# A change to a kernel

A Trainium2 kernel in raw Bass. Each change is traced through the code before it is run; then its result is given, and at the end why.

## The inputs

From the reference program:

~~~python
D_MODEL = 1024
BATCH = 1
SEQ = 256
DEPTH = 2
MIX_WIDTH = D_MODEL
POOL_WIDTH = MIX_WIDTH // 2
POOL_WINDOWS = (2, 4, 8, 16)
N_POOL_GROUPS = len(POOL_WINDOWS)
POOL_GROUP = POOL_WIDTH // N_POOL_GROUPS
ATTN_WIDTH = MIX_WIDTH - POOL_WIDTH
HEAD_DIM = 64
N_HEADS = ATTN_WIDTH // HEAD_DIM
N_KV_HEADS = 2
GQA_GROUP = N_HEADS // N_KV_HEADS
WINDOW = 128
BLOCK = 128
Q_OFF = POOL_WIDTH
K_OFF = Q_OFF + N_HEADS * HEAD_DIM
V_OFF = K_OFF + N_KV_HEADS * HEAD_DIM
IN_WIDTH = V_OFF + N_KV_HEADS * HEAD_DIM
N_KEYS = 128
N_EXPERTS = N_KEYS * N_KEYS
PEER_HEADS = 8
PEER_TOPK = 16
D_KEY = 256
D_HALF = D_KEY // 2
PEER_CHUNK = 128
RMS_EPS = 1e-6
N_MOD = 6
GRID_W = 64
ROPE_THETA = 10000.0
EPS = 1e-6
NEG_INF = -1e30
Q_BLOCK = 128
MLA_HEADS = 4
MLA_Q_RANK = 192
MLA_KV_RANK = 128
MLA_NOPE_DIM = 64
MLA_ROPE_DIM = 32
MLA_V_DIM = 64
DIFF_HEADS = 4
DIFF_QK_DIM = 32
DIFF_V_DIM = 64
SWA_Q_HEADS = 4
SWA_KV_HEADS = 2
SWA_GROUP = SWA_Q_HEADS // SWA_KV_HEADS
SWA_HEAD_DIM = 64
def setup_inputs(seed=0):
    out = dict(first_inputs(seed))
    for name, value in second_inputs(seed + 1).items():
        if name != "x":
            out[name + "_2"] = value
    return out
def setup_inputs(seed=0):
    import zlib
    import numpy as np
    out = dict(_drawn_inputs(seed))
    spreads = {}
    factors = {'norm2_g': 3.08,
     'q_norm_g': 5.02,
     'k_norm_g': 4.904,
     'mla_q_norm_g_2': 6.429,
     'diff_lambda_q1_2': 3.85,
     'diff_lambda_k1_2': 4.184,
     'diff_lambda_q2_2': 5.688,
     'diff_lambda_k2_2': 8.0,
     'diff_subln_g_2': 2.725,
     'swa_sinks_2': 8.0,
     'attn_sinks': 5.49,
     'out_g_mla_2': 2.982}
    for name, (base, spread) in spreads.items():
        noise = np.random.default_rng([zlib.crc32(name.encode()), seed]).standard_normal(out[name].shape)
        drawn = base * np.exp(spread * noise) if base else spread * noise
        out[name] = __import__('jax').numpy.asarray(drawn.astype(out[name].dtype))
    for name, factor in factors.items():
        out[name] = (out[name] * factor).astype(out[name].dtype)
    return out
~~~

## The kernel

This version passes the check below. Parts that the changes do not touch are left out, as marked.

~~~python
import math
from contextlib import ExitStack
import numpy as np
import concourse.bass as bass
from concourse import mybir
F32 = mybir.dt.float32
I32 = mybir.dt.int32
U32 = mybir.dt.uint32
ALU = mybir.AluOpType
ACT = mybir.ActivationFunctionType
AX = mybir.AxisListType.X
L = 2
SLOTS = 12
SLOT = 2048
GSLOTS = list(range(8)) + [12]
WSLOTS = list(range(8, 12))
PAR = 3720
TINY = -3.0e38
EPS = 1e-6
C_ID, C_ND, C_ROPE, C_IOTA, C_END = 0, 128, 640, 1024, 1040
C_SM = C_ND
P1 = dict(n1=(0, 1024), n2=(1024, 1024), ps=(2048, 512), qg=(2560, 64), kg=(2624, 64), sink=(2688, 8), mg=(2696, 1024))
P2 = dict(n1=(0, 1024), n2=(1024, 1024), q=(2048, 192), kv=(2240, 128), lam=(2368, 128), sub=(2496, 64), sink=(2560, 4),
          oa=(2564, 256), oc=(2820, 256), od=(3076, 256))
X_CKV, X_KR, X_BQ, X_BV, X_SQ, X_SV, X_NV = 192, 320, 0, 512, 768, 1152, 1280
X_AT = dict(B0=0, B1=256, B2=512, C0=768, C1=1024, D2=1280)
# ... lines 27 to 37 stand in the diff
        self.n = 0
    def to(self, n):
        while self.n < n:
            self.n += 1
            yield True
class Tally:
    def __init__(self, make):
        self.make, self.sem, self.count, self.value, self.dry, self.newest = make, {}, {}, {}, True, {}
    def named(self, name):
        if name not in self.sem:
            self.sem[name] = self.make(name)
        return self.sem[name]
    def up(self, name, *idx):
        return self.add(1, name, *idx)
    def landed(self, name, *idx):
        return self.add(16, name, *idx)
    def add(self, by, name, *idx):
        sem = self.named(name)
        self.count[name] = self.count.get(name, 0) + by
        self.value[(name, *idx)] = self.count[name]
        self.newest[name[0:2]] = sem, self.count[name]
        return sem, by
    def at(self, name, *idx):
        sem = self.named(name)
        return sem, 1 if self.dry else self.value[(name, *idx)]
    def last(self, name):
        return self.named(name), self.count[name]
    def by(self, engine):
        return self.newest[engine + "."]
    def restart(self):
        self.count, self.dry, self.newest = {}, False, {}
class Line:
    def __init__(self, e):
        self.e, self.seen = e, {}
    def wait_ge(self, sem, value):
        if self.seen.get(id(sem), 0) < value:
            self.seen[id(sem)] = value
            self.e.wait_ge(sem, value)
class Dry:
    def op(self, *a, **k):
        return self
    wait_ge = then_inc = nop = dma_start = indirect_dma_start = matmul = transpose = activation = op
    memset = tensor_copy = tensor_tensor = tensor_scalar = scalar_tensor_tensor = tensor_tensor_reduce = op
    reciprocal = reduce_max = reduce_sum = max = max_index = match_replace = op
class Ring:
    def __init__(self, places, held=None):
        self.places, self.n, self.held, self.where = places, 0, dict(held or {}), {}
    def take(self, key, until):
        u = self.places[self.n % len(self.places)]
        self.n += 1
        freed, self.held[u], self.where[key] = self.held.get(u), until, u
        return u, freed
def bc(ap, shape):
# ... lines 91 to 106 left out
FIRST = dict(B0=2, B1=3)
CHUNK = dict(a=0, b=1, c=2, d=3)
EVAC = dict(B0="a", B1="v", B2="a", C0="a", C1="v", D0="a", D1="v", D2="a", b="v", a="a", c="a", d="v")
def build(nc, I, out):
    with ExitStack() as ctx:
# ... lines 112 to 189 left out
        def first_groups(l, t):
            out = []
            for hg in range(2):
                q = [qT[0:64, hg * 4 + i, 0:128] for i in range(4)]
                k = [kT[0:64, hg, :] for i in range(4)]
                out.append(Group(("m", l, t, hg), t, q, k,
                                 lambda i, kc, hg=hg: prj1[:, kc, 1152 + hg * 64:1152 + (hg + 1) * 64],
                                 (t + 1) * 128, 1.0, [("a.qkT", l, t, 0), ("v.qkT", l, t, 1), ("a.qkT", l, t, 2)],
# ... lines 198 to 215 left out
                out[f"w{t}"] = Group(
                    ("s", l, f"w{t}"), t, [WT[i // 2 * 64:i // 2 * 64 + 64, i % 2, s] for i in range(4)],
                    [WT[i // 2 * 64:i // 2 * 64 + 64, 2, :] for i in range(4)],
                    lambda i, kc: prj2[:, kc, X_SV + (i // 2) * 64:X_SV + (i // 2 + 1) * 64], 256, 1.0,
                    [(engine_of(u) + ".wT", l, u) for u in range(2)], 512, 0, vready=[(EVAC["C1"] + ".prj", l, "C1")],
                    biased=True, sink=par2("sink"))
                out[f"n{t}"] = Group(
                    ("s", l, f"n{t}"), t, [NT[i // 2 * 64:i // 2 * 64 + 64, i % 2, s] for i in range(4)],
                    [NT[i // 2 * 64:i // 2 * 64 + 64, 2 + i % 2, :] for i in range(4)],
                    lambda i, kc: prj2[:, kc, X_NV + i * 64:X_NV + (i + 1) * 64], 256, 1.0,
                    [(EVAC[n] + ".prj", l, n) for n in ("D0", "D1")], 768, 0, vready=[(EVAC["D2"] + ".prj", l, "D2")],
                    biased=True)
            for n, g in enumerate(ORDER):
                out[g].pair = 2 * (n % 2)
                out[g].before = out[ORDER[n - 2]] if n > 1 else None
            return [out[g] for g in ORDER]
        in_g, in_w, in_2, in_a, in_b, singles = None, None, None, None, None, None
        freed_by = {}
        def weights(ring, key):
            return slot(ring.where[key])
        def sp_program(e):
            sp = Line(e)
            def load(ring, key, src, n, until):
                u, freed = ring.take(key, until)
                if freed:
                    sp.wait_ge(*at(*freed))
                sp.e.dma_start(slot(u)[:, 0:n], src).then_inc(*landed(f"ld{u}", *key))
            def hold(ring, key, until):
                _, freed_by[key] = ring.take(key, until)
            def late():
                k = Clock()
                for i, (l, b) in enumerate(ADA[EARLY:]):
                    yield from k.to(LATE[i])
                    load(in_w, ("ada", l, b), I["wada"][l * 24 + b], 2048, ("pe.ada", l, b))
                    if b > 8:
                        sp.wait_ge(*at("v.part", 1, b - 1))
                    sp.e.dma_start(BIAS[0:1, :], I["bada"][1:2, b * 256:(b + 1) * 256]).then_inc(*landed("ld_bias", b))
            def pre(l, t):
                k = Clock()
                if (l, t) == (1, 0):
                    sp.wait_ge(*at("v.h2", 0, 1))
                    sp.e.dma_start(PARB[:, 1024:PAR], I["par1"][1, 1024:PAR].partition_broadcast(128)).then_inc(*landed("ld_par", 1))
                for i, j in enumerate(PROJ):
                    yield from k.to(WHEN["proj"] + 3 * i)
                    if (l, t) == (0, 0) and i == 0:
                        sp.wait_ge(*at("pe.ada", 0, 4))
                    load(in_w, ("win", l, t, j), I["win1"][l * 5 + j], 2048, ("pe.proj", l, t, j))
                    if (l, t) == (0, 0) and i == 2:
                        sp.e.dma_start(PARB[:, 1024:PAR], I["par1"][0, 1024:PAR].partition_broadcast(128)).then_inc(*landed("ld_par", 0))
                yield from k.to(WHEN["pool"])
                load(in_w, ("mg", l, t), I[f"mg{t}"], 512 * (t + 1), ("pe.pool", l, t))
                yield from k.to(WHEN["pw"])
                load(in_w, ("pw", l, t), I["poolw"][l], 512, ("pe.pw", l, t))
# ... lines 269 to 281 stand in the diff
            sp.e.dma_start(CST, I["cst"]).then_inc(*landed("ld_cst"))
            sp.e.dma_start(PARB[:, 32:80], I["cols"]).then_inc(*landed("ld_cols"))
            sp.wait_ge(*at("v.zero"))
            sp.e.dma_start(MOD[0:1, 2048:5120], I["bada"][0:1, 2048:5120]).then_inc(*landed("ld_mod", 0))
            sp.e.dma_start(G2[0:1, :], I["bada"][0:1, 5120:6144]).then_inc(*landed("ld_g2", 0))
            sp.e.dma_start(SKB, I["skT"][0]).then_inc(*landed("ld_sk", 0))
            def enter():
                sp.wait_ge(*at("v.h2", 1, 1))
                sp.wait_ge(*at("a.ada", 1, 23))
                sp.e.dma_start(PARB[:, 0:3332], I["par2"][0].partition_broadcast(128)).then_inc(*landed("ld_par2", 0))
                sp.wait_ge(*at("v.bias", "m", 1, 1, 1))
                sp.e.dma_start(CST[:, C_SM:C_SM + 512], I["sm"]).then_inc(*landed("ld_sm"))
                in_2.held.update(in_w.held)
                for i, u in enumerate(LAST):
                    in_2.held[u] = ("pe.vsum", 3, 128 - len(LAST) + i)
                load_A(0)
                sp.wait_ge(*at("v.dot", 3, 122))
                load_256(0, "B0")
                load_256(0, "B1")
                yield True
            def load_A(l):
                load(in_2, ("w2", l, "A0"), I["win2a"][l], 1536, ("pe.A", l, 1))
                load(in_2, ("w2", l, "A1"), I["win2b"][l], 1280, ("pe.A", l, 1))
            def load_256(l, name):
                j = ("B0", "B1", "B2", "C0", "C1", "D0", "D1", "D2").index(name)
                load(in_2, ("w2", l, name), I["win2"][l * 8 + j], 2048, ("pe.prj", l, name))
            def hold_map(l, g):
                hold(in_2, ("s", l, g), ("pe.pv", "s", l, g))
            drive(pre, head, nothing(), late(), lambda p, b: None, lambda p: None, enter)
            for l in range(L):
                if l > 0:
                    sp.wait_ge(*at("v.n2", l - 1, 1))
                    sp.e.dma_start(PARB[:, 0:3332], I["par2"][l].partition_broadcast(128)).then_inc(*landed("ld_par2", l))
                    load_A(l)
                    load_256(l, "B0")
                    load_256(l, "B1")
                load_256(l, "B2")
                load(in_2, ("wuq", l), I["wuq"][l], 768, ("pe.uq", l, 1))
                hold(in_2, ("ct", l), ("pe.ukv", l, 1))
                load(in_2, ("wukv", l), I["wukv"][l], 512, ("pe.ukv", l, 1))
                hold_map(l, "d0")
                load_256(l, "C0")
                hold_map(l, "d1")
                load_256(l, "C1")
                hold_map(l, "d2")
                load_256(l, "D0")
                hold_map(l, "d3")
                load_256(l, "D1")
                hold_map(l, "m0")
                load_256(l, "D2")
                for g in ("m1", "w0", "w1"):
                    hold_map(l, g)
                for t in range(2):
                    load(in_2, ("s", l, f"n{t}"), I["nab"][l * 2 + t], 1024, ("pe.pv", "s", l, f"n{t}"))
                    freed_by[("s", l, f"n{t}")] = None
                for s in SECTIONS:
                    load(in_2, ("wo", l, s), I["wout2"][l * 4 + CHUNK[s]], 2048, ("pe.out2", l, s, 1))
                for b in range(16):
                    load(in_2, ("wup", l, b), I["wup"][l * 16 + b], 2048, ("pe.up", l, b))
                    load(in_2, ("wdn", l, b), I["wdn"][l * 16 + b], 2048, ("pe.down", l, b, 1))
            sp.wait_ge(*at("v.n2", 1, 1))
            sp.e.dma_start(PARB[:, 0:1024], I["fing"].partition_broadcast(128)).then_inc(*landed("ld_fin"))
            for t in range(2):
                sp.wait_ge(*at("v.fin", t))
                sp.e.dma_start(out[t * 128:(t + 1) * 128, :], X[:, t, :]).then_inc(*landed("st_out", t))
            sp.wait_ge(*at("st_out", 1))
        def pool_program(e):
            pool = Line(e)
            for l, b in ADA[0:EARLY]:
                if (l, b) == (0, 8):
                    pool.wait_ge(*at("pe.proj", 0, 0, PROJ[0]))
                u, freed = in_g.take(("ada", l, b), ("pe.ada", l, b))
                if freed:
                    pool.wait_ge(*at(*freed))
                pool.e.dma_start(slot(u), I["wada"][l * 24 + b]).then_inc(*landed(f"ga{u}", "ada", l, b))
            for p, (l, t) in enumerate(TILES):
                for j in range(128):
                    if j % 16 == 0:
                        pool.wait_ge(*at("v.eid", l, t, j // 16))
                    u, freed = in_g.take(("uv", p, j), ("pe.vsum", p, j))
                    pool.wait_ge(*at(*freed))
                    pool.e.indirect_dma_start(
                        out=slot(u), out_offset=None, in_=I[f"uv{l}"],
                        in_offset=bass.IndirectOffsetOnAxis(ap=EID[:, t * 128 + j:t * 128 + j + 1], axis=0),
                    ).then_inc(*landed(f"ga{u}", p, j))
        def nothing():
            while True:
                yield True
        def drive(pre, head, early, late, experts, finish, enter):
            mixer = pre(0, 0)
            for k in range(WHEN["T0"] + 1):
                next(mixer)
            for _ in range(9):
                next(early)
            for k in range(WHEN["T0"] + 1, WHEN["end"] + 1):
                next(mixer, None)
                if k in range(18, 57, 3) or WHEN["n2"] <= k < WHEN["n2"] + 3:
                    next(early)
            h0, h1 = head(0, 0, 0), head(0, 0, 1)
            for k in range(WHEN["head"] + 1):
                next(h0, None)
                if k >= 10:
                    next(h1, None)
                if 8 <= k < 18:
                    next(early)
            live = [late, h1]
            for p, (l, t) in enumerate(TILES):
                for b in range(129):
                    if p > 0 and b == 2:
                        finish(p - 1)
                    experts(p, b)
                    if b % 16 == 1 and b < 96:
                        live.append(head(l, t, 2 + b // 16))
                    elif p == 3:
# ... lines 396 to 405 stand in the diff
        def pe_program(e):
            pe = Line(e)
            def mm(dst, a, b, start, stop):
                return pe.e.matmul(dst, a, b, start=start, stop=stop)
            def matvec(l, b, ring, banks):
                key = ("ada", l, b)
                u = ring.where[key]
                w = slot(u).rearrange("p (k n) -> p k n", k=8)
                bk, freed = banks.take(key, ("v.col" if b < 8 else "a.ada", l, b))
                if freed:
                    pe.wait_ge(*at(*freed))
                pe.wait_ge(*at("v.crep"))
                pe.wait_ge(*at(("ga%d" if ring is in_g else "ld%d") % u, *key))
                for k in range(8):
                    j = k % 4 * 32
                    p = mm(PS[j:j + 32, bk, 0:256], CREP[:, k, :], w[:, k, :], k < 4, k >= 4)
                p.then_inc(*up("pe.ada", l, b))
            def spread(l, b, banks):
                bk, R = banks.where[("ada", l, b)], ACC[:, b % 2, 0:256]
                pe.wait_ge(*at("a.part" if b < 8 else "v.part", l, b))
                if b < 8:
                    for c in range(2):
                        p = mm(PS[:, bk, 256 + c:257 + c], R[:, c * 128:(c + 1) * 128], ONES[:, 0:1], True, True)
                else:
                    p = mm(PS[:, bk, 256:512], ONES, R, True, True)
                p.then_inc(*up("pe.adb", l, b))
            def early():
                for blocks in (ADA[0:8], ADA[8:20], ADA[20:EARLY]):
                    for i, x in enumerate(blocks):
                        matvec(*x, in_g, in_a)
                        if i > 0:
                            spread(*blocks[i - 1], in_a)
                        yield True
                    spread(*blocks[-1], in_a)
                    yield True
            def late():
                k = Clock()
                todo = ADA[EARLY:]
                for i, x in enumerate(todo):
                    yield from k.to(LATE[i] + 1)
                    if x in BATCH:
                        pe.wait_ge(*at("v.bias", "m", *BATCH[x], 1))
                    matvec(*x, in_w, in_b)
                    if i > 0 and x not in BATCH:
                        spread(*todo[i - 1], in_b)
                    if i + 1 == len(todo) or todo[i + 1] in BATCH:
                        yield from k.to(LATE[i] + 3)
                        spread(*x, in_b)
            def transposes(l, t, which, h):
                pe.wait_ge(*at("ld_cst"))
                pe.wait_ge(*at(*h))
                for c4 in range(2):
# ... lines 458 to 467 left out
            def have(ring, key):
                pe.wait_ge(*at(f"ld{ring.where[key]}", *key))
                return weights(ring, key)
            def by_tokens(bk, t, w, width):
                wv = w[:, 0:8 * width].rearrange("p (k n) -> p k n", k=8)
                for k in range(8):
                    p = mm(PS[:, bk, 0:width], HT[:, k, t * 128:(t + 1) * 128], wv[:, k, :], k == 0, k == 7)
# ... lines 475 to 517 left out
            def pre(l, t):
                k = Clock()
                yield from k.to(WHEN["T0"])
                transposes(l, t, 0, ("v.h1", l, t))
                for i, j in enumerate(PROJ):
                    yield from k.to(WHEN["proj"] + 3 * i)
                    have_hT(l, t, 0)
                    w = have(in_w, ("win", l, t, j))
                    bk, freed = singles.take(("proj", l, t, j), (engine_of(i) + ".proj", l, t, j))
                    if freed:
                        pe.wait_ge(*at(*freed))
                    by_tokens(bk, t, w, 256).then_inc(*up("pe.proj", l, t, j))
                yield from k.to(WHEN["qkT"])
                pe.wait_ge(*at("v.qkn", l, t))
                heads = prj1[:, t, 512:1152].rearrange("p (i d) -> p i d", i=10)
                heads_T("qkT", "ava", [heads[:, i, :] for i in range(10)], 64, l, t)
                yield from k.to(WHEN["pool"])
                mg = have(in_w, ("mg", l, t))[:, 0:512 * (t + 1)].rearrange("p (a g s) -> p a g s", a=t + 1, g=4)
                bk, freed = singles.take(("plT", l, t), ("a.plT", l, t))
                pe.wait_ge(*at(*freed))
                for a in range(t + 1):
                    pe.wait_ge(*at("v.proj", l, a, 0))
                    pe.wait_ge(*at("a.proj", l, a, 1))
                for g in range(4):
                    for a in range(t + 1):
                        p = mm(PS[:, bk, g * 128:(g + 1) * 128], prj1[:, a, g * 128:(g + 1) * 128], mg[:, a, g, :], a == 0, a == t)
                p.then_inc(*up("pe.pool", l, t))
                yield from k.to(WHEN["pw"])
                pw = have(in_w, ("pw", l, t))
                bk, freed = singles.take(("pw", l, t), ("v.pw", l, t))
                pe.wait_ge(*at(*freed))
                pe.wait_ge(*at("a.plT", l, t))
                for g in range(4):
                    p = mm(PS[:, bk, g * 128:(g + 1) * 128], plT[:, g, :], pw[:, g * 128:(g + 1) * 128], True, True)
                p.then_inc(*up("pe.pw", l, t))
                g0, g1_ = first_groups(l, t)
                yield from k.to(WHEN["s0"])
                pe.wait_ge(*at("a.proj", l, t, 4))
                if l == 1:
                    pe.wait_ge(*at("a.ada", 1, 19 if t == 0 else 23))
                scores(g0)
                yield from k.to(WHEN["s1"])
                pe.wait_ge(*at("v.bias", *g0.key))
                scores(g1_)
                yield from k.to(WHEN["pT0"])
                P, PT0 = p_views(in_w, g0)
                p_transposes(g0, P)
                yield from k.to(WHEN["pT1"])
                P, PT1 = p_views(in_w, g1_)
                p_transposes(g1_, P)
                yield from k.to(WHEN["pv0"])
                values(g0, PT0)
                yield from k.to(WHEN["pv1"])
                values(g1_, PT1)
# ... lines 572 to 578 stand in the diff
                    if freed:
                        pe.wait_ge(*at(*freed))
                    by_tokens(bk, t, w, 256).then_inc(*up("pe.out", l, t, j))
                yield from k.to(WHEN["T2"])
                transposes(l, t, 2, ("v.h2", l, t))
            def head(l, t, h):
# ... lines 585 to 591 stand in the diff
                for i in range(2):
                    yield from k.to(2 * i)
                    for c in range(8):
                        p = mm(PS[:, 7, i * 128:(i + 1) * 128], wv[:, c, i * 128:(i + 1) * 128],
                               HT[:, c, t * 128:(t + 1) * 128], c == 0, c == 7)
                p.then_inc(*up("pe.q", l, t, h))
                yield from k.to(WHEN["sk"])
                pe.wait_ge(*at("ld_sk", l))
                pe.wait_ge(*at("a.half", l, t, h))
                for i in range(2):
                    p = mm(PS[:, 7, 256 + i * 128:384 + i * 128], HALF[:, h % 2, i, :], sk[:, i, :], True, True)
                p.then_inc(*up("pe.sk", l, t, h))
            def experts(p, b):
                if b == 0:
                    return
                j = b - 1
                if b == 1 and p == 0:
                    pe.wait_ge(*at("a.ada", 0, 23))
                    pe.wait_ge(*at("v.col", 1, 7))
                if b == 1 and p > 0:
                    pe.wait_ge(*at("v.xe", *TILES[p - 1]))
                pe.wait_ge(*at("a.diag", p, j))
                x = weights(in_g, ("uv", p, j))
                for hf in range(2):
                    m = mm(PS[:, hf, :], DG[:, (p * 128 + j) % 4, :], x[:, 1024 + hf * 512:1536 + hf * 512], j == 0, j == 127)
                m.then_inc(*up("pe.vsum", p, j))
            def project_A(l, t):
                have_hT(2 + l, t, 0)
                bk, freed = singles.take(("A", l, t), ("v.cn", l, t))
                if freed:
                    pe.wait_ge(*at(*freed))
                for name, o, n in (("A0", 0, 192), ("A1", 192, 160)):
                    w = have(in_2, ("w2", l, name))[:, 0:8 * n].rearrange("p (k n) -> p k n", k=8)
                    for k in range(8):
                        p = mm(PS[:, bk, o:o + n], HT[:, k, t * 128:(t + 1) * 128], w[:, k, :], k == 0, k == 7)
                p.then_inc(*up("pe.A", l, t))
            def enter():
                k = Clock()
                yield from k.to(4)
                transposes(2, 0, 0, ("v.n1", 0, 0))
                yield from k.to(9)
                project_A(0, 0)
            drive(pre, head, early(), late(), experts, lambda p: None, enter)
            def project(l, name, parts=(0, 1)):
                for t in parts if name in FIRST else range(2):
                    have_hT(2 + l, t, 0)
                w = have(in_2, ("w2", l, name)).rearrange("p (k n) -> p k n", k=8)
                if name in FIRST:
                    bk = singles.where[("prj", l, name)] = FIRST[name] if l == 0 else FIRST[name] - 2
                    if l > 0:
                        pe.wait_ge(*at("v.xf", l - 1, 0))
                else:
                    bk, freed = singles.take(("prj", l, name), (EVAC[name] + ".prj", l, name))
# ... lines 645 to 662 left out
            def lift(l, t):
# ... lines 664 to 667 left out
                wu = have(in_2, ("wuq", l))[:, 0:768].rearrange("p (k n) -> p k n", k=2)
# ... lines 669 to 672 left out
                wk = have(in_2, ("wukv", l))
# ... lines 674 to 690 left out
            def out2(l, s, t):
                w = have(in_2, ("wo", l, s)).rearrange("p (c n) -> p c n", c=2)
# ... lines 693 to 700 left out
            def widen(l, b, ts):
                wv = have(in_2, ("wup", l, b)).rearrange("p (k n) -> p k n", k=8)
# ... lines 703 to 709 left out
                for i in range(2):
                    for k in range(8):
                        p = mm(PS[:, bk, i * 256 + cols.start:i * 256 + cols.stop], wv[:, k, i * 128:(i + 1) * 128],
# ... lines 713 to 715 left out
            def down(l, b, t, halves=(0, 1)):
                wd = have(in_2, ("wdn", l, b))
# ... lines 718 to 804 left out
        def act_program(e):
# ... lines 806 to 830 left out
            def late():
                k = Clock()
                todo = ADA[EARLY:]
                for i, x in enumerate(todo):
                    yield from k.to(LATE[i] + 2)
# ... lines 836 to 838 left out
                    if i + 1 == len(todo) or todo[i + 1] in BATCH:
                        yield from k.to(LATE[i] + 4)
# ... lines 841 to 892 left out
            def pre(l, t):
# ... lines 894 to 902 left out
                yield from k.to(WHEN["T0"] + 2)
# ... lines 904 to 910 left out
                def projected(i):
                    j = PROJ[i]
                    a.wait_ge(*at("pe.proj", l, t, j))
                    if i == 0 and l > 0:
                        a.wait_ge(*at("pe.pv", "m", l - 1, 1, 1))
                    copy(prj1[:, t, j * 256:(j + 1) * 256], PS[:, singles.where[("proj", l, t, j)], 0:256]).then_inc(
                        *up("a.proj", l, t, j))
                yield from k.to(WHEN["proj"] + 3)
                projected(0)
                yield from k.to(WHEN["proj"] + 9)
                projected(2)
                yield from k.to(WHEN["qk"] + 1)
                s = sc(f"qk{t}", 10)
                a.wait_ge(*at("v.qks", l, t))
                a.e.activation(s, s, ACT.Sqrt, bias=EPSC, scale=1.0 / 64).then_inc(*up("a.rms", "qk", l, t))
                yield from k.to(WHEN["proj"] + 15)
                projected(4)
                yield from k.to(WHEN["qkT"] + 3)
                if (l, t) != (0, 0):
                    a.wait_ge(*at("pe.score", "m", *TILES[l * 2 + t - 1], 1))
                evac_heads("qkT", qT, 0, 0, 4, 64, l, t, 0.125)
                evac_heads("qkT", kT, 2, 0, 2, 64, l, t)
                yield from k.to(WHEN["pool"] + 3)
                a.wait_ge(*at("pe.pool", l, t))
                if (l, t) != (0, 0):
                    a.wait_ge(*at("pe.pw", *TILES[l * 2 + t - 1]))
                copy(plT, PS[:, singles.where[("plT", l, t)], :].rearrange("p (g s) -> p g s", g=4)).then_inc(*up("a.plT", l, t))
                g0, g1_ = first_groups(l, t)
                yield from k.to(WHEN["s0"] + 4)
                softmax(g0, in_w)
                yield from k.to(WHEN["s1"] + 4)
                softmax(g1_, in_w)
                yield from k.to(WHEN["pT0"] + 3)
                evac_pT(g0, in_w)
                yield from k.to(WHEN["pT1"] + 3)
                evac_pT(g1_, in_w)
                yield from k.to(WHEN["pv1"] + 5)
                a.wait_ge(*at("v.att", *g1_.key))
                rms_in_hT(f"yn{t}", ("yn", l, t), t, [H[:, t, 0:512], H[:, t, 512:1024]], 512.0)
                yield from k.to(WHEN["T1"] + 2)
# ... lines 951 to 956 left out
            def head(l, t, h):
                k = Clock()
                n = (l * 2 + t) * 8 + h
                yield from k.to(WHEN["sk"] - 1)
                a.wait_ge(*at("pe.q", l, t, h))
                if n > 1:
                    a.wait_ge(*at("pe.sk", *TILES[(n - 2) // 8], (n - 2) % 8))
                copy(HALF[:, h % 2], PS[:, 7, 0:256].rearrange("p (i s) -> p i s", i=2)).then_inc(*up("a.half", l, t, h))
                yield from k.to(WHEN["sk"] + 3)
                a.wait_ge(*at("pe.sk", l, t, h))
                if n > 1:
                    a.wait_ge(*at("v.top", *TILES[(n - 2) // 8], (n - 2) % 8))
                copy(S[:, h % 2], PS[:, 7, 256:512].rearrange("p (i s) -> p i s", i=2)).then_inc(*up("a.s", l, t, h))
                yield from k.to(WHEN["top"] + 8)
                V = TV[:, n % 2 * 64:n % 2 * 64 + 64]
                j = (t * 8 + h) * 16
                a.wait_ge(*at("v.best", l, t, h))
                a.e.activation(GATE[:, j:j + 16], V[:, 32:48], ACT.Exp, bias=V[:, 48:49], scale=1.0,
                               accum_out=V[:, 49:50]).then_inc(*up("a.gate", l, t, h))
            def experts(p, b):
                if b == 0:
                    return
                l, t = TILES[p]
# ... lines 980 to 992 left out
            def begin(l, t):
                a.wait_ge(*at(*(("v.xe", 1, t) if l == 0 else ("v.xf", l - 1, t))))
                rms(f"s1{t}", ("s1", l, t), [X[:, t, :]], 1024.0, JV2)
# ... lines 996 to 1015 left out
            drive(pre, head, early(), late(), experts, lambda p: None, enter)
# ... lines 1017 to 1110 left out
        def dve_program(e):
# ... lines 1112 to 1120 left out
            def ts(dst, a, s1, s2, op0, op1):
                own()
                if op1 is None:
                    return v.e.tensor_scalar(dst, a, s1, None, op0)
                return v.e.tensor_scalar(dst, a, s1, s2, op0, op1)
# ... lines 1126 to 1160 left out
            def late():
                k = Clock()
                for i, x in enumerate(ADA[EARLY:]):
                    yield from k.to(LATE[i] + 2)
# ... lines 1165 to 1240 left out
            def pre(l, t):
# ... lines 1242 to 1245 left out
                yield from k.to(WHEN["T0"] + 3)
# ... lines 1247 to 1255 left out
                def projected(i):
                    j = PROJ[i]
                    v.wait_ge(*at("pe.proj", l, t, j))
                    if l > 0:
                        v.wait_ge(*at("pe.pv", "m", l - 1, 1, 1))
                    cp(prj1[:, t, j * 256:(j + 1) * 256], PS[:, singles.where[("proj", l, t, j)], 0:256]).then_inc(
                        *up("v.proj", l, t, j))
                yield from k.to(WHEN["proj"] + 6)
                projected(1)
                yield from k.to(WHEN["qk"])
                q = prj1[:, t, 512:1152].rearrange("p (i d) -> p i d", i=10)
                sq = JD[:, 0:640].rearrange("p (i d) -> p i d", i=10)
                s = sc(f"qk{t}", 10)
                v.wait_ge(*at("a.proj", l, t, 2))
                v.wait_ge(*at("a.proj", l, t, 4))
                tt(sq, q, q, ALU.mult).then_inc(*up("v.c"))
                own()
                v.e.reduce_sum(s, sq, AX).then_inc(*up("v.qks", l, t))
                yield from k.to(WHEN["proj"] + 12)
                projected(3)
                yield from k.to(WHEN["qk"] + 3)
                inverse(f"qk{t}", 10, ("qk", l, t))
                if t == 0:
                    v.wait_ge(*at("ld_par", l))
                tt(q, q, bc(s.unsqueeze(2), [128, 10, 64]), ALU.mult).then_inc(*up("v.c"))
                tt(q[:, 0:8, :], q[:, 0:8, :], bc(par1("qg").unsqueeze(1), [128, 8, 64]), ALU.mult).then_inc(*up("v.c"))
                tt(q[:, 8:10, :], q[:, 8:10, :], bc(par1("kg").unsqueeze(1), [128, 2, 64]), ALU.mult).then_inc(*up("v.qkn", l, t))
                yield from k.to(WHEN["qkT"] + 3)
                if (l, t) != (0, 0):
                    v.wait_ge(*at("pe.score", "m", *TILES[l * 2 + t - 1], 1))
                evac_heads("qkT", qT, 1, 4, 4, 64, l, t, 0.125)
                g0, g1_ = first_groups(l, t)
                yield from k.to(WHEN["s0"] + 3)
                bias_and_max(g0, in_w, distance_bias(t))
                yield from k.to(WHEN["pw"] + 4)
                v.wait_ge(*at("pe.pw", l, t))
                v.wait_ge(*at("pe.hT", l, t, 0, 1))
                tt(H[:, t, 0:512], PS[:, singles.where[("pw", l, t)], :], par1("ps"), ALU.mult).then_inc(*up("v.pw", l, t))
                yield from k.to(WHEN["s0"] + 6)
                row_sums(g0, in_w)
                yield from k.to(WHEN["s1"] + 3)
                bias_and_max(g1_, in_w, distance_bias(t))
                yield from k.to(WHEN["s1"] + 6)
                row_sums(g1_, in_w)
                yield from k.to(WHEN["pT0"] + 3)
                evac_pT(g0, in_w)
                yield from k.to(WHEN["pT1"] + 3)
                evac_pT(g1_, in_w)
                yield from k.to(WHEN["pv0"] + 3)
                attended(g0)
                yield from k.to(WHEN["pv1"] + 3)
                attended(g1_)
                yield from k.to(WHEN["pv1"] + 7)
                s = inverse(f"yn{t}", 2, ("yn", l, t))
                for j in range(2):
                    y = H[:, t, j * 512:(j + 1) * 512]
                    ins = stt(y, y, s[:, j:j + 1], par1("mg")[:, j * 512:(j + 1) * 512], ALU.mult, ALU.mult)
                ins.then_inc(*up("v.yn", l, t))
                yield from k.to(WHEN["T1"] + 3)
# ... lines 1315 to 1321 stand in the diff
                    tt(x, JD[:, 0:256], x, ALU.add).then_inc(*up("v.out", l, t, j))
                if t == 0:
                    v.wait_ge(*at("a.ada", l, 19))
                    stt(sc2, sc2, 1.0, par1("n2"), ALU.add, ALU.mult).then_inc(*up("v.c"))
                yield from k.to(WHEN["n2"] + 2)
                s = inverse(f"n2{t}", 1, ("n2", l, t))
                v.wait_ge(*at("pe.hT", l, t, 1, 1))
                stt(H[:, t, :], X[:, t, :], s, sc2, ALU.mult, ALU.mult).then_inc(*up("v.c"))
                tt(H[:, t, :], H[:, t, :], sh2, ALU.add).then_inc(*up("v.h2", l, t))
                yield from k.to(WHEN["T2"] + 3)
                evac_hT(l, t, 2)
            def head(l, t, h):
                k = Clock()
                yield from k.to(WHEN["top"])
                n = (l * 2 + t) * 8 + h
                V, Ix = TV[:, n % 2 * 64:n % 2 * 64 + 64], TI[:, n % 2 * 64:n % 2 * 64 + 64]
                v.wait_ge(*at("a.s", l, t, h))
                for p in range(2):
                    s, js = S[:, h % 2, p, :], JS[:, p * 128:(p + 1) * 128]
                    w, ix = V[:, p * 16:p * 16 + 16], Ix[:, p * 16:p * 16 + 16]
                    v.e.max(w[:, 0:8], s).then_inc(*up("v.c"))
                    own()
                    v.e.max_index(ix[:, 0:8], w[:, 0:8], s)
                    v.e.match_replace(js, w[:, 0:8], s, TINY).then_inc(*up("v.c"))
                    yield from k.to(WHEN["top"] + 1 + 2 * p)
                    own()
                    v.e.max(w[:, 8:16], js).then_inc(*up("v.c"))
                    own()
                    v.e.max_index(ix[:, 8:16], w[:, 8:16], js).then_inc(*(up("v.c") if p == 0 else up("v.top", l, t, h)))
                    yield from k.to(WHEN["top"] + 2 + 2 * p)
                v.wait_ge(*at("v.top", l, t, h))
                cd = TC[:, 0:256]
                tt(cd.rearrange("p (a b) -> p a b", a=16), bc(V[:, 0:16].unsqueeze(2), [128, 16, 16]),
                   bc(V[:, 16:32].unsqueeze(1), [128, 16, 16]), ALU.add).then_inc(*up("v.c"))
                own()
                w, ix, js = V[:, 32:48], Ix[:, 32:48], JS[:, 0:256]
                v.e.max(w[:, 0:8], cd).then_inc(*up("v.c"))
                yield from k.to(WHEN["top"] + 5)
                own()
                v.e.max_index(ix[:, 0:8], w[:, 0:8], cd)
                v.e.match_replace(js, w[:, 0:8], cd, TINY).then_inc(*up("v.c"))
                own()
                ts(V[:, 48:49], w[:, 0:1], -1.0, None, ALU.mult, None)
                v.e.max(w[:, 8:16], js).then_inc(*up("v.best", l, t, h))
                yield from k.to(WHEN["top"] + 6)
                v.wait_ge(*at("v.best", l, t, h))
                v.e.max_index(ix[:, 8:16], w[:, 8:16], js).then_inc(*up("v.c"))
                own()
                ts(Ix[:, 48:64], ix, 4, None, ALU.logical_shift_right, None).then_inc(*up("v.c"))
                own()
                ts(ix, ix, 15, None, ALU.bitwise_and, None)
                cp(JS[:, 256:272], Ix[:, 48:64]).then_inc(*up("v.c"))
                own()
# ... lines 1375 to 1396 left out
            def experts(p, b):
                l, t = TILES[p]
# ... lines 1399 to 1404 left out
            def add_experts(p):
                l, t = TILES[p]
# ... lines 1407 to 1427 left out
            def first_norm(l, t):
                s = inverse(f"s1{t}", 1, ("s1", l, t))
# ... lines 1430 to 1447 left out
            drive(pre, head, early(), late(), experts, add_experts, enter)
# ... lines 1449 to 1608 left out
        in_g, in_w, in_2, in_a, in_b, singles = fresh()
        for program in programs:
            program(Dry())
        places = in_g.where, in_w.where, in_2.where, in_a.where, in_b.where, singles.where
        T.restart()
        in_g, in_w, in_2, in_a, in_b, singles = fresh()
        in_g.where, in_w.where, in_2.where, in_a.where, in_b.where, singles.where = places
# ... lines 1616 to 1657 left out
def layout(v):
# ... lines 1659 to 1679 left out
    o["wq"] = cols(a["peer_wq"], 256)
# ... lines 1681 to 1715 left out
def declare(nc, arrays):
    I = {k: nc.dram_tensor("in_" + k, a.shape, mybir.dt.from_np(a.dtype), kind="ExternalInput").ap()
         for k, a in arrays.items()}
    I["modd"] = nc.dram_tensor("modd", (1, 6144), F32).ap()
    out = nc.dram_tensor("out_x", (256, 1024), F32, kind="ExternalOutput").ap()
    build(nc, I, out)
# ... lines 1722 to 1729 left out
~~~

## The check

Each version is built for the chip and then run in the instruction-level simulator with its race detector on. The run must end, and the outputs must be finite and agree with the reference within bounds. A version can fail by a data race, a semaphore race, a deadlock, NaN or inf, wrong values, a read of memory that it has not written, or a refusal by the build. The simulator fills memory that was never written with NaN and refuses most reads of bytes that still belong to an earlier tile.

## Change 1, to the kernel above

~~~diff
--- before.py
+++ after.py
@@ -27,11 +27,11 @@
 TILES = [(l, t) for l in range(L) for t in range(2)]
 ADA = [(l, b) for l in range(L) for b in range(24)]
 EARLY = 32
-LATE = [97 + 2 * i for i in range(12)] + [2 * 129 + 10 + 2 * i for i in range(4)]
+LATE = [106 + 2 * i for i in range(12)] + [2 * 129 + 10 + 2 * i for i in range(4)]
 BATCH = {(1, 8): (0, 1), (1, 20): (1, 0)}
 PROJ = (2, 3, 4, 0, 1)
 LAST = [GSLOTS[(EARLY + 512 + i) % len(GSLOTS)] for i in range(len(GSLOTS))]
-WHEN = dict(T0=3, proj=7, qk=17, qkT=22, pool=26, s0=30, pw=32, s1=34, pT0=36, pT1=40, pv0=41, pv1=45, T1=54, out=58,
+WHEN = dict(T0=3, proj=7, qk=17, qkT=22, pool=26, s0=30, pw=32, s1=34, pT0=36, pT1=40, pv0=41, pv1=45, T1=53, out=57,
             n2=71, T2=74, end=78, sk=6, top=10, head=22, enter=88)
 class Clock:
     def __init__(self):
@@ -269,13 +269,15 @@
                 for hg in range(2):
                     hold(in_w, ("m", l, t, hg), ("pe.pv", "m", l, t, hg))
                 for j in range(4):
-                    yield from k.to(WHEN["out"] + 3 * j)
+                    yield from k.to(WHEN["out"] + 2 * j)
                     load(in_w, ("wout", l, t, j), I["wout1"][l * 4 + j], 2048, ("pe.out", l, t, j))
             def head(l, t, h):
                 if (l, t, h) == (1, 0, 0):
                     sp.wait_ge(*at("pe.sk", 0, 1, 7))
                     sp.e.dma_start(SKB, I["skT"][1]).then_inc(*landed("ld_sk", 1))
-                load(in_w, ("wq", l, t, h), I["wq"][l * 8 + h], 2048, ("pe.q", l, t, h))
+                if t == 0 or h > 1:
+                    load(in_w, ("wq", l, t, h), I["wq"][l * 8 + (h if t == 0 else 7 - h)], 2048,
+                         ("pe.q", l, t, h) if t > 0 or h < 6 else ("pe.q", l, 1, 7 - h))
                 yield True
             sp.e.dma_start(COND[:, 0:8], I["cT"]).then_inc(*landed("ld_c"))
             sp.e.dma_start(X, I["x"].rearrange("(t p) d -> p t d", p=128)).then_inc(*landed("ld_x"))
@@ -396,10 +398,10 @@
                         if b == WHEN["enter"]:
                             live.append(enter())
                     else:
-                        if b == (18 if p == 0 else 4):
+                        if b == (4 if p == 1 else 2):
                             live.append(pre(*TILES[p + 1]))
-                        if b in ((98, 112) if p == 0 else (92, 106)):
-                            live.append(head(*TILES[p + 1], 0 if b < 100 else 1))
+                        if b in (92, 106):
+                            live.append(head(*TILES[p + 1], 0 if b == 92 else 1))
                     for g in live:
                         next(g, None)
             finish(3)
@@ -572,7 +574,7 @@
                 yield from k.to(WHEN["T1"])
                 transposes(l, t, 1, ("v.yn", l, t))
                 for j in range(4):
-                    yield from k.to(WHEN["out"] + 3 * j)
+                    yield from k.to(WHEN["out"] + 2 * j)
                     have_hT(l, t, 1)
                     w = have(in_w, ("wout", l, t, j))
                     bk, freed = singles.take(("out", l, t, j), ("v.out", l, t, j))
@@ -585,7 +587,7 @@
                 k = Clock()
                 have_hT(l, t, 2)
                 sk = SKB.rearrange("p (a n) -> p a n", a=2)
-                wv = have(in_w, ("wq", l, t, h)).rearrange("p (k n) -> p k n", k=8)
+                wv = have(in_w, ("wq", l, t, h) if t == 0 or h > 1 else ("wq", l, 0, 7 - h)).rearrange("p (k n) -> p k n", k=8)
                 n = (l * 2 + t) * 8 + h
                 if n > 0:
                     pe.wait_ge(*at("a.s", *TILES[(n - 1) // 8], (n - 1) % 8))
@@ -1315,7 +1317,7 @@
                 evac_hT(l, t, 1)
                 v.wait_ge(*at("a.ada", l, 11))
                 for j in range(4):
-                    yield from k.to(WHEN["out"] + 3 * j + 3)
+                    yield from k.to(WHEN["out"] + 2 * j + 3)
                     v.wait_ge(*at("pe.out", l, t, j))
                     x = X[:, t, j * 256:(j + 1) * 256]
                     tt(JD[:, 0:256], PS[:, singles.where[("out", l, t, j)], 0:256], g1[:, j * 256:(j + 1) * 256], ALU.mult).then_inc(*up("v.c"))
~~~

### Trace

1. Hunks in order.
 - `LATE`: its first twelve entries move from 97..119 to 106..128. This touches ring `in_w`, banks `in_b`, `BIAS`, `ACC` and the `ada` semaphores.
 - `WHEN`: `T1` 54→53 and `out` 58→57.
 - SP `pre`: the `wout` loads come every 2 steps.
 - SP `head`: tile t=1 loads only for h=2..7, from block 7-h. The t=0 loads of h=6,7 are held until `pe.q` of (l,1,1) and (l,1,0).
 - `drive`: `pre(0,1)` starts at b=2 (was 18), `pre(1,0)` stays at 4, and `pre(1,1)` starts at 2 (was 4). The next tile's heads start at 92 and 106 everywhere.
 - PE `pre`: out spacing 2.
 - PE `head`: t=1, h=0,1 read key `("wq", l, 0, 7-h)`.
 - Vector `pre`: out spacing 2.

2. Head order. At t=1, h=0 uses key (l,0,7), so block 7. h=1 uses (l,0,6), so block 6. h=2 loads `7 - h` = 5, and h=7 loads block 0. Each block 0..7 is used exactly once. Does position matter? `SKB` is one table for all heads of a layer. `GATE` is written at `(t * 8 + h) * 16`, and the gathers take columns `t * 128 + j`, waiting on `v.eid` of `j // 16`. `experts` accumulates all 128 columns into banks 0 and 1, `j == 0` starting and `j == 127` stopping. Permuting the heads only permutes the fp32 sum. Values hold.

3. Hold keys. For t=0, h=6 the release is `("pe.q", l, 1, 7 - h)` = (l,1,1), and (l,1,1) reads `("wq", l, 0, 6)`. For h=7 it is (l,1,0), which reads (l,0,7). Both heads of a pair read the slot in PE order, and matmuls complete in program order, so the later `pe.q` covers the earlier reader.

4. Does another load overwrite the held slots? Code after `k.to(w)` runs at start+w. In p=0 with start 2, `wout` is taken at b=59, 61, 63, 65. Head 6 is appended at b=65, behind `pre` in `live`, so its take follows wout 3. Head 7 takes at b=81. Heads (0,1,0) at 92 and (0,1,1) at 106 take nothing. `late` takes at 106, 108, 110. With four `WSLOTS`, number them wq6→s, wq7→s+1, ada8→s+2, ada9→s+3, ada10→s. The last waits for `pe.q`(0,1,1), which PE issues at b=108 (`k.to(2*i)`, i=1). PE needs ada10 only at 111. No cycle, no overwrite.

5. Same for p=2: wq6 at 65, wq7 at 81, then p=3 takes at b=1, 17 and 33. The take at 33 reuses the wq6 slot, released at p=2, b=108. Closed.

6. Semaphore of the moved read: `have` waits on `ld{u}` at the value of key (l,0,7-h). The slot gets no further load until the matching `pe.q`, so no other increment can meet that wait. PE already waited for the value at t=0, and `Line.seen` may skip it harmlessly. Key (l,0,7-h) was recorded by `take`, so the lookup exists.

7. Are the other slots safe with four fewer takes? In p=0 the order around the maps is proj4 (21), mg (28), wq4 (33), pw (34), m0, m1, wq5 (49), wout0 (59). m0 follows proj4's slot and m1 follows mg's. `hold` recomputes `freed_by`. wout1 and wout2 reuse the map slots, released by `pe.pv` at b=43 and 47. At `enter`, `in_2.held.update(in_w.held)` carries the `pe.q` releases of (1,1,4..7), issued by b=83, before 88. Any rotation is waited for.

8. Does late data destroy layer-0 modulation? `pre(0,1)` uses `g1` up to 2+66=68 and `sh2`/`sc2` at 2+73=75. The first late block is at 107 on PE. `par1` of layer 1 still waits for `v.h2`(0,1). Blocks (1,20..23) do not move.

9. Score banks against `in_b`. The (1,8) matvec waits `v.bias`(m,0,1,1), on Vector at 2+37=39, before 107. `scores` for (1,0) waits `a.ada`(1,19) and runs at p=1, b=34. The last late block is loaded at 128, multiplied at clock 129 (p=1, b=0) and spread at 131 (b=2). For (1,1), scores run at p=2, b=32 and wait `a.ada`(1,23); that block's spread is at clock 277 (b=19). Both guards remain.

10. Late work now crosses into p=1. PE at p=1, b=1 waits `v.xe` of (0,0), produced by `add_experts(0)` on Vector at b=2. Vector at b=1 (clock 130) reaches late work for block 19, but PE issued `pe.ada`(1,19) at b=0, ahead of its own wait. The spread of block 18 is also issued at b=0. SP at 128 waits `v.part`(1,18), clock 126+2=128 on Vector, which needs PE at 127. No cycle.

11. Does `add_experts(0)` at b=2 disturb `ACC[:, 1, 0:256]`, read by the spread of block 19 at b=2? Its body is lines 1407 to 1427, left out. This overlap is new, since the old batch ended by about 123. No printed line shows such a write, so it stays a residual risk.

12. `pre(1,1)` starts at p=2, b=2. `finish(p - 1)` runs before `live` in that same step, so Vector issues the expert addition to `X[:, 1]` ahead of any `pre` work. The Scalar side must wait for `v.xe` in lines 894 to 902, left out. The second half of `HT` served (0,1), whose heads were projected by p=1, b=83.

13. SP interleaving in p=2: P0 (9), ada20 (10), ada21 (12), P1 (12), ada22 (14), P2 (15), ada23 (16), wq3 (17), P3 (18), P4 (21). PE order: P0, ada20 (11), P1 (12), ada21 (13), ada22 and P2 (15), ada23 (17). SP's wait for `v.part`(1,20) at b=12 needs PE at 11 only. At b=16 it needs Vector's `projected(1)` at 15, fed by P1 at 12. No load waits for a use behind itself.

14. `pre(0,1)` at p=0, b=2 follows the PE waits `a.ada`(0,23) and `v.col`(1,7) at b=1, so the early banks are drained before its transposes at b=5. `have_hT(0,1,2)` for head 0 at 92 follows T2 at 76 and its evacuation at 79.

15. Out spacing: PE runs out j at 57+2j, Vector at 60+2j. `singles.take` hands PE `v.out` releases to wait for. Even if out 1 at 59 waited for out 0 evacuated at 60, the printed work before it on Vector needs PE only up to 57. `JD` is reused inside Vector through `tt`, as before. Vector finishes at 66, before `n2` at 71. T1 at 53 waits `v.yn` from 52; out 0 at 57 follows evacuation at 55 and 56.

16. Weighing: no printed line gives a fault. The riskiest new access is PE reading `("wq", l, 0, 7-h)` long after its load; it is closed by the release `("pe.q", l, 1, 7 - h)` given to `load`. The residue is the hidden `add_experts` body beside the spread of block 19. The forecast is a pass.

Verdict before the run: it passes the check (chance of passing: 80 in 100).

### Result

The version passed the check. It also gave the right result on a Trainium2 chip.

## Why change 1 passed

A near version deadlocked:

~~~text
DeadlockException: Deadlock detected!
simulate(): machine quiescent with 42 timeline(s) still parked — deadlock:
  core 0 I-1014: parked on SemWait { wait: SyncWait { sync_type: semaphore, id: 129, ant_name: Some("pe_vsum"), wait_mode: sem_ge_imm, wait_value: Some(108), wait_reg: None }, receive_overhead_ns: 8 }
  core 0 I-119: parked on SemWait { wait: SyncWait { sync_type: semaphore, id: 119, ant_name: Some("pe_q"), wait_mode: sem_ge_imm, wait_value: Some(10), wait_reg: None }, receive_overhead_ns: 0 }
[cut]
~~~

From that version to this one:

~~~diff
--- before.py
+++ after.py
@@ -32,5 +32,5 @@
 PROJ = (2, 3, 4, 0, 1)
 LAST = [GSLOTS[(EARLY + 512 + i) % len(GSLOTS)] for i in range(len(GSLOTS))]
-WHEN = dict(T0=3, proj=7, qk=17, qkT=22, pool=26, s0=30, pw=32, s1=34, pT0=36, pT1=40, pv0=41, pv1=45, T1=54, out=58,
+WHEN = dict(T0=3, proj=7, qk=17, qkT=22, pool=26, s0=30, pw=32, s1=34, pT0=36, pT1=40, pv0=41, pv1=45, T1=53, out=57,
             n2=71, T2=74, end=78, sk=6, top=10, head=22, enter=88)
 class Clock:
@@ -270,5 +270,5 @@
                     hold(in_w, ("m", l, t, hg), ("pe.pv", "m", l, t, hg))
                 for j in range(4):
-                    yield from k.to(WHEN["out"] + 3 * j)
+                    yield from k.to(WHEN["out"] + 2 * j)
                     load(in_w, ("wout", l, t, j), I["wout1"][l * 4 + j], 2048, ("pe.out", l, t, j))
             def head(l, t, h):
@@ -399,5 +399,5 @@
                             live.append(enter())
                     else:
-                        if b == 4:
+                        if b == (4 if p == 1 else 2):
                             live.append(pre(*TILES[p + 1]))
                         if b in (92, 106):
@@ -575,5 +575,5 @@
                 transposes(l, t, 1, ("v.yn", l, t))
                 for j in range(4):
-                    yield from k.to(WHEN["out"] + 3 * j)
+                    yield from k.to(WHEN["out"] + 2 * j)
                     have_hT(l, t, 1)
                     w = have(in_w, ("wout", l, t, j))
@@ -1318,5 +1318,5 @@
                 v.wait_ge(*at("a.ada", l, 11))
                 for j in range(4):
-                    yield from k.to(WHEN["out"] + 3 * j + 3)
+                    yield from k.to(WHEN["out"] + 2 * j + 3)
                     v.wait_ge(*at("pe.out", l, t, j))
                     x = X[:, t, j * 256:(j + 1) * 256]
~~~

The tight place is the slot order of `in_w`, which has four `WSLOTS`. Head 6's weights are loaded at b=65 but stay held until `("pe.q", l, 1, 7 - h)`. In `pre(0,1)`, started at b=2, the `wout` loads run at 2+57+2j: 59, 61, 63 and 65. Head 6 is appended after `pre`, so its take follows the last `wout`. The next takes are wq7 (81), (1,8) (106), (1,9) (108) and (1,10) (110). Only (1,10) reuses the wq6 slot. PE reaches `pe.q`(0,1,1) at 108 and needs (1,10) at 111.

In the near version `pre(0,1)` starts at 4 and the `wout` loads run at 4+58+3j: 62, 65, 68 and 71. Two of them, then wq7, follow wq6, and (1,8) gets the wq6 slot. SP waits at 106 for `pe.q`(0,1,1). PE needs (1,8) at 107, ahead of that increment at 108, so neither moves.

The message fits: `pe_q` waits for 10, and (0,1,1) is the tenth head. `pe_vsum` waits for 108, while PE at b=107 has issued 107. I-119 is likely SP's load of (1,8), and I-1014 likely a Pool gather. The deciding rule comes from the code: a load waits for its slot's release, and each engine issues in its generator order.

The trace in hindsight. The forecast was right. Step 4 decided it: it put wq6 behind the last `wout`, gave (1,10) the reused slot, and compared release 108 with need 111. Step 16 names the moved read and its release as the riskiest access; the near run shows that the margin of step 4, in the same release, was the tight one. Step 11 rested on the hidden `add_experts` body and step 12 partly on left-out Scalar lines. The passing simulator run, with its race detector on, reports no fault in either overlap; the correct chip result shows none there either.

To carry over. When a load in a rotating ring is held for a much later consumer, count the takes after it and find which one reuses its slot. Then check that the consuming engine issues the release before it waits for that reusing load.
